# A change to a kernel

A Trainium2 kernel in raw Bass. Each change is traced through the code before it is run; then its result is given, and at the end why.

## The inputs

From the reference program:

~~~python
D_MODEL = 2048
BATCH = 1
SEQ = 256
DEPTH = 1
GLA_HEADS = 4
GLA_DK = 256
GLA_DV = 512
GLA_GATE_RANK = 16
GLA_GATE_TEMP = 16.0
GLA_CHUNK = 64
DSA_HEADS = 16
DSA_HEAD_DIM = 128
IDX_HEADS = 16
IDX_DIM = 64
DSA_TOPK = 256
DSA_QBLOCK = 128
MEM_LEN = 256
XATTN_HEADS = 4
XATTN_HEAD_DIM = D_MODEL // XATTN_HEADS
PEER_HEADS = 8
PEER_NKEYS = 128
PEER_NEXPERTS = PEER_NKEYS * PEER_NKEYS
PEER_KEY_DIM = 256
PEER_HALF = PEER_KEY_DIM // 2
PEER_TOPK = 16
PEER_BLOCK = 64
ROPE_THETA = 10000.0
RMS_EPS = 1e-6
IN_WIDTHS = (
    GLA_HEADS * GLA_DK,
    GLA_HEADS * GLA_DK,
    GLA_HEADS * GLA_DV,
    GLA_HEADS * GLA_DV,
    GLA_GATE_RANK,
    DSA_HEADS * DSA_HEAD_DIM,
    DSA_HEAD_DIM,
    DSA_HEAD_DIM,
    IDX_HEADS * IDX_DIM,
    IDX_DIM,
    IDX_HEADS,
    D_MODEL,
    D_MODEL,
)
IN_DIM = sum(IN_WIDTHS)
kernel_name = "hybrid_gla_dsa_peer_block"
_drawn_inputs = setup_inputs
def setup_inputs(seed: int = 0) -> dict:
    key = jax.random.key(seed)
    ks = jax.random.split(key, 24)
    f32 = jnp.float32
    D = D_MODEL
    L = DEPTH
    def nrm(k, shape, scale):
        return jax.random.normal(k, shape, f32) * scale
    def gain(k, shape):
        return 1.0 + 0.02 * jax.random.normal(k, shape, f32)
    return {
        "x": nrm(ks[0], (BATCH, SEQ, D), 1.0),
        "mem": nrm(ks[1], (BATCH, MEM_LEN, D), 1.0),
        "positions": jnp.broadcast_to(jnp.arange(SEQ, dtype=jnp.int32), (BATCH, SEQ)),
        "norm_mix_g": gain(ks[2], (L, D)),
        "w_in": nrm(ks[3], (L, D, IN_DIM), D ** -0.5),
        "gla_gate_w2": nrm(ks[4], (L, GLA_GATE_RANK, GLA_HEADS * GLA_DK), GLA_GATE_RANK ** -0.5),
        "gla_gate_b": nrm(ks[5], (L, GLA_HEADS * GLA_DK), 0.1),
        "gla_head_norm_g": gain(ks[6], (L, GLA_HEADS, GLA_DV)),
        "w_proj_gla": nrm(ks[7], (L, GLA_HEADS * GLA_DV, D), (GLA_HEADS * GLA_DV) ** -0.5),
        "w_proj_dsa": nrm(ks[8], (L, DSA_HEADS * DSA_HEAD_DIM, D), (DSA_HEADS * DSA_HEAD_DIM) ** -0.5),
        "w_out": nrm(ks[9], (L, D, D), D ** -0.5),
        "norm_x_g": gain(ks[10], (L, D)),
        "norm_mem_g": gain(ks[11], (L, D)),
        "w_xq": nrm(ks[12], (L, D, XATTN_HEADS * XATTN_HEAD_DIM), D ** -0.5),
        "w_xk": nrm(ks[13], (L, D, XATTN_HEADS * XATTN_HEAD_DIM), D ** -0.5),
        "w_xv": nrm(ks[14], (L, D, XATTN_HEADS * XATTN_HEAD_DIM), D ** -0.5),
        "w_xo": nrm(ks[15], (L, XATTN_HEADS * XATTN_HEAD_DIM, D), (XATTN_HEADS * XATTN_HEAD_DIM) ** -0.5),
        "norm_ffn_g": gain(ks[16], (L, D)),
        "peer_wq": nrm(ks[17], (L, D, PEER_HEADS * PEER_KEY_DIM), D ** -0.5),
        "peer_sub_keys": nrm(ks[18], (L, PEER_HEADS, 2, PEER_NKEYS, PEER_HALF), PEER_HALF ** -0.5),
        "peer_u": nrm(ks[19], (L, PEER_NEXPERTS, D), D ** -0.5),
        "peer_v": nrm(ks[20], (L, PEER_NEXPERTS, D), 0.5),
        "norm_final_g": gain(ks[21], (D,)),
    }
def setup_inputs(seed=0):
    import zlib
    import numpy as np
    out = dict(_drawn_inputs(seed))
    spreads = {}
    factors = {'gla_head_norm_g': 2.787,
     'norm_x_g': 4.819,
     'norm_mem_g': 3.886,
     'norm_final_g': 7.622,
     'norm_ffn_g': 5.867}
    for name, (base, spread) in spreads.items():
        noise = np.random.default_rng([zlib.crc32(name.encode()), seed]).standard_normal(out[name].shape)
        drawn = base * np.exp(spread * noise) if base else spread * noise
        out[name] = jnp.asarray(drawn.astype(out[name].dtype))
    for name, factor in factors.items():
        out[name] = (out[name] * factor).astype(out[name].dtype)
    return out
~~~

## The kernel

This version passes the check below. Parts that the changes do not touch are left out, as marked.

~~~python
from contextlib import ExitStack, contextmanager
import numpy as np
import concourse.bass as bass
from concourse import mybir
F32 = mybir.dt.float32
F32R = mybir.dt.float32r
BF16 = mybir.dt.bfloat16
I32 = mybir.dt.int32
U32 = mybir.dt.uint32
ALU = mybir.AluOpType
ACT = mybir.ActivationFunctionType
AX = mybir.AxisListType
P = 128
T = 256
TT = T // P
D = 2048
KT = D // P
# ... lines 18 to 21 left out
GLA_H, DK, DV, RANK = 4, 256, 512, 16
GATE_TEMP = 16.0
DSA_H, DH, IDX_H, IDX_D = 16, 128, 16, 64
TOPK = min(256, T // 4)
XH, XD = 4, D // 4
PEER_H, NKEYS, PTOP = 8, 128, 16
# ... lines 28 to 30 left out
VCOLS = D // 2
LATE = tuple(range(GROUPS - 4, GROUPS))
EARLY = LATE[0]
STEPS = 2 * NKEYS
PER_BATCH = 2 * BATCH
LATE_ROWS = 2 * PTOP * len(LATE)
LATE_ALONE = (1, 6, 11, 16, 21, 26, 31)
LATE_PAIRED = (33, 36, 38, 41, 43, 46, 48, 51, 53, 56, 58)
TILES_GROW = {48: 24}
ROWS_GROW = {len(LATE_ALONE): 8, 18: 16, 19: 16}
# ... lines 41 to 46 stand in the diff
COLS_KEPT = 4
COLS_ASIDE = 4
COLS_RINGED = 6
COLS_BY_VECTOR = 3
COLS = 6
# ... lines 52 to 54 left out
COL = {}
_at = 0
for _name, _w in (("g_q", GLA_H * DK), ("g_k", GLA_H * DK), ("g_v", GLA_H * DV), ("g_r", GLA_H * DV), ("g_low", RANK),
                  ("d_q", DSA_H * DH), ("d_k", DH), ("d_v", DH), ("i_q", IDX_H * IDX_D), ("i_k", IDX_D), ("i_w", IDX_H),
                  ("gate_a", D), ("gate_b", D)):
    COL[_name] = _at
# ... lines 61 to 79 left out
C_END = C_IOTA + NKEYS
# ... lines 81 to 90 left out
def constants():
# ... lines 92 to 94 left out
    for n, m in enumerate(LEVELS):
        c[:, C_MASK + n * P:C_MASK + (n + 1) * P] = (j // (2 * m) == i // (2 * m)) & (j % (2 * m) < m) & (i % (2 * m) >= m)
    for d, inv, sgn in ((DH, INV_D, SGN_D), (IDX_D, INV_I, SGN_I)):
# ... lines 98 to 102 left out
    c[:, C_IOTA:] = np.arange(NKEYS, dtype=np.float32)
# ... lines 104 to 106 left out
        self.eng, self.sem, self.apart, self.base, self.n = eng, sem, apart, 0, 0
# ... lines 108 to 111 left out
        for ins in steps:
# ... lines 113 to 137 left out
def hybrid_block(nc, a):
    ctx = ExitStack()
    sems = {}
    def sem(name):
        if name not in sems:
            sems[name] = ctx.enter_context(nc.semaphore(name))
        return sems[name]
    base = (nc.sbuf_base + 63) // 64 * 64
    K = 1024
    def sb(name, shape, at, dt=F32):
        return nc.alloc_sbuf_tensor_at("b_" + name, [P] + list(shape), dt, offset=base + int(at))[:]
    RAW, HI, LO, ACTV, ATTN, HT, SCR, MRG, WRK, SML = (0, 32 * K, 48 * K, 64 * K, 96 * K, 128 * K, 144 * K, 160 * K,
                                                       176 * K, 192 * K)
    raw = sb("raw", [2 * UQ, UK, CH], RAW)
# ... lines 152 to 157 left out
    hT = sb("hT", [KT, T], HT)
    scr = sb("scr", [KT, T], SCR)
    merged = sb("merged", [KT, T], MRG)
    xN = sb("xN", [TT, D], MRG)
    kcT = sb("kcT", [KT, T], MRG)
    vcN = sb("vcN", [TT, D], WRK)
    memN = sb("memN", [TT, D], SCR)
    memT = sb("memT", [KT, T], WRK)
    SMALLW = 3 * P + IDX_H + RANK
    ROWS = DH + IDX_H + RANK
    small_w = sb("small_w", [KT, SMALLW], ATTN)
    cos_d, sin_d, cos_i, sin_i = (sb(n, [T], WRK + k * K) for k, n in enumerate(("cos_d", "sin_d", "cos_i", "sin_i")))
    kiT = sb("kiT", [T], WRK + 4 * K)
    kdT = sb("kdT", [T], WRK + 5 * K)
    vdN = sb("vdN", [TT, DH], WRK + 6 * K)
# ... lines 173 to 176 left out
    idx_w = sb("idx_w", [TT, IDX_H], WRK + 14.5 * K)
# ... lines 178 to 201 left out
    hN = sb("hN", [TT, D], WRK)
    xnN = sb("xnN", [TT, D], HT)
    skN = sb("skN", [2 * PEER_H, P], MRG)
    skT = sb("skT", [2 * PEER_H, P], MRG + 8 * K)
    qp = sb("qp", [2, 2, T], MRG)
# ... lines 207 to 214 stand in the diff
    late_sum = sb("late_sum", [D], RAW + 64 * K)
    row_hot = sb("row_hot", [ROWS_HELD, UNIT, NKEYS], MRG)
    row_ahead = sb("row_ahead", [MADE_AHEAD, UNIT, NKEYS], SCR, BF16)
    col_ahead = [sb(f"col_ahead{n}", [UNIT, NKEYS], WRK + (8 + 2 * n) * K) for n in range(MADE_AHEAD - 4)]
    col_ring = sb("col_ring", [COLS, UNIT, NKEYS], MRG + 4 * K)
    oct_rows = sb("oct_rows", [ROWS_HELD, UNIT, NKEYS], MRG)
    oct_kept = sb("oct_kept", [COLS_KEPT, UNIT, NKEYS], SCR)
    oct_aside = sb("oct_aside", [COLS_ASIDE, UNIT, NKEYS], HT)
    oct_ring = sb("oct_ring", [COLS_RINGED, UNIT, NKEYS], MRG + 4 * K)
    e_hi = sb("e_hi", [2, BATCH, T], MRG, F32R)
    e_lo = sb("e_lo", [2, BATCH, T], MRG + 4 * K, F32R)
# ... lines 226 to 232 stand in the diff
    gains = sb("gains", [G_ROWS], s1 + K)
    g_low = sb("g_low", [T], s1 + K + 384)
    rstd = sb("rstd", [T], s1 + 2 * K + 384)
    masked = sb("masked", [TT, P], s1 + 3 * K + 384)
    sg = sb("sg", [2, 2, T], s1 + 4 * K + 384)
    low_rows = sb("low_rows", [TT, RANK], s1 + 5 * K + 384)
# ... lines 239 to 243 left out
    chosen = sb("chosen", [2, PTOP, PTOP], R + 2 * K)
# ... lines 245 to 247 left out
    tv = sb("tv", [2, PTOP], s0)
    ti = sb("ti", [2, PTOP], s0 + 128, U32)
    tif = sb("tif", [2, PTOP], s0 + 256)
    cv = sb("cv", [PTOP], s0 + 384)
    ci = sb("ci", [PTOP], s0 + 448, U32)
    cpart = sb("cpart", [2, PTOP], s0 + 512, U32)
    cpartf = sb("cpartf", [2, PTOP], s0 + 640)
# ... lines 255 to 259 left out
    stat = sb("stat", [8], s2 + 128)
# ... lines 261 to 267 left out
    assert SML + 4 * C_MASK + 4 * D <= s1 + 4 * K + 384
# ... lines 269 to 273 left out
    bank = [nc.alloc_psum_tensor(f"bank{n}", [P, 512], F32)[:] for n in range(8)]
# ... lines 275 to 285 left out
    def load_pair(sp, apart, p, sources):
        for c, (w, col) in enumerate(sources):
            rows = w.rearrange("(q k p) n -> q p k n", q=UQ, p=P)
            for q in range(UQ):
                apart(w_split, unit(p, c, q) - 2 * UQ + 1)
                sp.dma_start(raw[:, UQ * c + q], rows[q][:, :, bass.ds(col, CH)]).then_inc(w_landed[UQ * c + q], 16)
    def split_high(act, p, c, quarters=range(UQ)):
        for q in quarters:
            act.wait_ge(w_landed[UQ * c + q], p * 16 + 16)
            wait(act, units_used, unit(p, c, q) - UQ + 1)
            act.activation(w_hi[:, q], raw[:, UQ * c + q], ACT.Copy).then_inc(w_high, 1)
# ... lines 297 to 300 left out
    def multiply(pe, p, c, hi, lo, tokens_out=False, operand=None, behind=None):
        wait(pe, bank_free[c], p)
        for q in range(UQ):
# ... lines 304 to 306 left out
            for n in range(2):
                for k in range(UK):
                    kt = UK * q + k
                    for t, (x, w) in enumerate(((hi, w_hi), (lo, w_hi), (hi, w_lo))):
# ... lines 311 to 319 left out
    def multiply_twin(pe, p, c, both, tokens_out=False):
        wait(pe, bank_free[c], p)
        for q in range(UQ):
            pe.wait_ge(w_split, unit(p, c, q) + 1)
            for n in range(2):
                cols = slice(n * P, (n + 1) * P)
                for k in range(UK):
                    kt = UK * q + k
                    first, last = q == 0 and k == 0, q == UQ - 1 and k == UK - 1
                    if tokens_out:
                        wide = (both[:, 0, kt, cols], w_both[:, :, q, k, :])
                        rest = (both[:, 1, kt, cols], w_hi[:, q, k, :])
                    else:
                        wide = (w_hi[:, q, k, cols], both[:, :, kt, :])
                        rest = (w_lo[:, q, k, cols], both[:, 0, kt, :])
                    pe.matmul(twin[c][n], *wide, start=first, stop=False, skip_group_check=True)
# ... lines 336 to 353 left out
    def squares(act, src):
        for q in range(4):
            k = slice(4 * q, 4 * q + 4)
            act.activation(scr[:, k], src[:, k], ACT.Square).then_inc(sem("squares"), 1)
    def sum_tiles(dve, tag):
        dve.wait_ge(sem("squares"), NORMS[tag] + 4)
        dve.tensor_reduce(rstd, scr.rearrange("p k t -> p t k"), AX.X, ALU.add).then_inc(sem("tile_sums"), 1)
# ... lines 361 to 363 left out
    def norm_root(act, tag):
        act.wait_ge(sem("norm_sums"), nth(NORMS, tag) + 1)
        act.activation(rstd, bank[6][:, 0:T], ACT.Sqrt, scale=1.0 / D, bias=const(EPSC)).then_inc(sem("norm_root"), 1)
    def norm_scale(dve, link, tag, src, row, quarters=range(4)):
        for q in quarters:
            if tag == "x":
                factor = bank[6][:, 0:T]
            else:
                factor = rstd
                if q == 0:
                    dve.wait_ge(sem("norm_root"), nth(NORMS, tag) + 1)
                    link(dve.reciprocal(rstd, rstd))
# ... lines 376 to 381 left out
    def operand_high(act, tag, src, hi):
        for q in range(4):
            if tag in NORMED:
                normed(act, tag, q + 1)
            act.activation(hi[:, 4 * q:4 * q + 4], src[:, 4 * q:4 * q + 4], ACT.Copy).then_inc(sem("operand_high"), 1)
# ... lines 387 to 389 left out
    def operand_low(eng, tag, src, hi, lo, pool=False, quarters=range(4)):
        for q in quarters:
            if (q in LOW_BY_POOL[tag]) == pool:
                eng.wait_ge(sem("operand_high"), nth(OPERANDS, tag, 4) + q + 1)
                s = slice(4 * q, 4 * q + 4)
                eng.tensor_tensor(lo[:, s], src[:, s], hi[:, s].bitcast(F32), ALU.subtract
                                  ).then_inc(sem("operand_low_pool" if pool else "operand_low"), 1)
    def residual_high(act, i):
        act.wait_ge(bank_free[1], XO + i + 1)
        for k in range(4 * i, 4 * i + 4):
            ins = act.activation(att_hi[:, k], hT[:, k], ACT.Copy, scale=gains[:, G_FFN + k:G_FFN + k + 1])
# ... lines 401 to 414 left out
        before = nth(TURNED, tag, 8)
# ... lines 416 to 422 left out
    def copy_in(act, tag, dst, steps=range(8)):
        before = nth(TURNED, tag, 8)
        for j in steps:
            act.wait_ge(sem("turned_in"), before + j + 1)
            act.activation(dst[:, 2 * j:2 * j + 2], bank[2 + j % 4].rearrange("p (k t) -> p k t", k=2),
                           ACT.Copy).then_inc(sem("copied_in"), 1)
# ... lines 429 to 444 left out
    def make_oct_cols(eng, o, done):
        for m in range(UNIT):
            at = P + UNIT * o + m
            ins = eng.tensor_scalar(oct_cols(o)[:, m], consts[:, C_IOTA:], turned[:, 1, at:at + 1], None, ALU.is_equal)
        ins.then_inc(sem(done), 1)
    def places(count, first, grow):
        place, back = [], []
        size = first
        for n in range(count):
            size += n in grow
            place.append(n if n < first else size - 1 if n in grow else place[n - size])
# ... lines 456 to 461 stand in the diff
    def raw_half(n):
        return v_raw[tile_place[n // 2]][:, n % 2 * VCOLS:(n % 2 + 1) * VCOLS]
    def routes_in(g):
        extra = GROUPS - EARLY - 2
# ... lines 466 to 471 left out
    def late_at(n):
        ahead = LATE_ALONE + LATE_PAIRED
        first, rest = ahead[-1] + 2, LATE_ROWS - len(ahead)
# ... lines 475 to 477 left out
        return [m for m in range(len(ahead), LATE_ROWS) if first + span * (m - len(ahead)) // rest == n]
# ... lines 479 to 490 left out
    w_in = a["w_in"][0]
    def square(name):
        return a[name][0]
    block = ctx.enter_context(nc.Block())
    @block.sync
    def _(sp):
        apart = Apart(sp, w_split)
# ... lines 498 to 507 stand in the diff
            with sp.Fori(lo, hi) as i:
                load_pair(sp, apart, first + i, [(w, i * 2 * CH + col + c * CH) for c in range(2)])
        def gated(first, gate, w):
            with sp.Fori(0, 4) as i:
                load_pair(sp, apart, i * 2 + first, [(w_in, i * 2 * CH + COL[gate] + c * CH) for c in range(2)])
                load_pair(sp, apart, i * 2 + first + 1, [(w, i * 2 * CH + c * CH) for c in range(2)])
        stream(DQ, 0, 4, w_in, COL["d_q"])
        gated(GB, "gate_b", square("w_proj_dsa"))
        with sp.Fori(0, GLA_H) as h:
            load_pair(sp, apart, h * 3 + GL, [(w_in, h * DK + COL[n]) for n in ("g_q", "g_k")])
            load_pair(sp, apart, h * 3 + GL + 1, [(w_in, h * DV + COL["g_v"] + c * CH) for c in range(2)])
            load_pair(sp, apart, h * 3 + GL + 2, [(w_in, h * DV + COL["g_r"] + c * CH) for c in range(2)])
# ... lines 520 to 522 left out
        sp.wait_ge(sem("unit_spread"), HALF + 2 * (COLS_KEPT + COLS_ASIDE))
        sp.wait_ge(sem("seeded"), 1)
        v_rows = a["peer_v"][0]
        for j in range(NKEYS):
            if j == 2:
                sp.wait_ge(sem("unit_spread"), UNITS)
            if j in TILES_GROW:
                sp.wait_ge(sem("e_split"), TILES_GROW[j])
            elif j >= 3:
# ... lines 532 to 544 stand in the diff
        apart = Apart(pool, sem("keep_ready"))
        def drop_hidden(out, in_, fill, done):
            pool.affine_select(out=out[:, 0:P], in_=in_[:, 0:P], compare_op=ALU.is_ge, fill=fill, base=0,
                               pattern=[[-1, P]], channel_multiplier=1)
            pool.affine_select(out=out[:, P:3 * P], in_=in_[:, P:3 * P], compare_op=ALU.is_ge, fill=fill, base=P,
                               pattern=[[-1, T]], channel_multiplier=1).then_inc(done, 1)
        operand_low(pool, "x", scr, act_hi, act_lo, pool=True)
        pool.wait_ge(sem("idx_added"), IDX_H)
# ... lines 553 to 600 left out
        for m in range(LATE_ROWS):
# ... lines 602 to 604 left out
            elif m >= 1:
                pool.wait_ge(sem("late_used"), m - row_back[m] + 1)
# ... lines 607 to 611 left out
    def _(act):
        act.dma_start(consts, a["consts"]).then_inc(sem("consts_landed"), 16)
        for dst, src in ((gain_rows[G_MIX:G_X], a["norm_mix_g"][0].rearrange("(k p) -> k p", p=P)),
# ... lines 615 to 620 left out
            act.dma_start(dst, src).then_inc(sem("gains_landed"), 16)
        act.wait_ge(sem("ones_ready"), 1)
        act.activation(stat[:, 4:5], ones[:, 0:1], ACT.Sqrt)
        act.wait_ge(sem("consts_landed"), 16)
        act.activation(eps, const(EPSC), ACT.Copy)
        copy_in(act, "x", hT, range(5))
        act.wait_ge(sem("x_summed"), 1)
        act.activation(stat[:, 0:2], gsum[:, 0:2], ACT.Sqrt, scale=1.0 / D, bias=const(EPSC)).then_inc(sem("x_root"), 1)
        copy_in(act, "x", hT, range(5, 8))
        act.wait_ge(sem("gains_turned"), 1)
        act.activation(gains, bank[7][:, 0:G_ROWS], ACT.Copy).then_inc(sem("gains_ready"), 1)
        split_high(act, 0, 0)
        operand_high(act, "x", scr, act_hi)
        for n, tab in enumerate((sin_d, cos_d, sin_i, cos_i)):
            act.wait_ge(sem("angles"), n + 1)
            act.activation(tab, tab, ACT.Sin).then_inc(sem("tables"), 1)
        def swap_halves(src, w, done):
            for s in range(0, P, w):
                o = s ^ w
                ins = act.activation(swap[s:s + w, 0:src.shape[1]], src[o:o + w], ACT.Copy)
            ins.then_inc(done, 1)
        act.wait_ge(sem("small_done"), 3)
        operand_ready(act, "x")
        swap_halves(bank[2][:, 0:T].unsqueeze(1), IDX_D // 2, sem("small_swapped"))
        act.wait_ge(sem("small_roped"), 1)
        swap_halves(bank[3][:, 0:T].unsqueeze(1), DH // 2, sem("small_swapped"))
        rows = bank[4][:, 0:TT * ROWS].rearrange("p (t d) -> p t d", t=TT)
        act.activation(vdN, rows[:, :, 0:DH], ACT.Copy)
        act.activation(idx_w, rows[:, :, DH:DH + IDX_H], ACT.Copy, scale=IDX_H ** -0.5)
        act.activation(low_rows, rows[:, :, DH + IDX_H:], ACT.Copy).then_inc(sem("small_copied"), 1)
        def index_relu(s):
            for h in range(4 * s, 4 * s + 4):
                act.wait_ge(sem("idx_scored"), h + 1)
                wait(act, sem("idx_added"), h - 1)
                act.activation(relu[:, h % 2], bank[2 + h % 4][:, 0:3 * P], ACT.Relu, scale=IDX_D ** -0.5
                               ).then_inc(sem("idx_relued"), 1)
        def dsa_exp(j, par):
            for hh in range(2):
                n = 2 * par + hh
                act.wait_ge(sem("dsa_max"), j * 2 + hh + 1)
                for t, (lo, hi) in enumerate(((0, 1), (1, 3))):
# ... lines 662 to 664 left out
        def dsa_copy_turned(j, par):
            for hh in range(2):
                n = 2 * par + hh
                act.wait_ge(sem("dsa_turned"), j * 2 + hh + 1)
                act.activation(probs[:, n], bank[2 + n][:, 0:3 * P].rearrange("p (b t) -> p b t", b=3), ACT.Copy
                               ).then_inc(sem("dsa_probsT"), 1)
        def dsa_high(j):
            for hh in range(2):
                act.wait_ge(sem("dsa_out"), j * 2 + hh + 1)
                act.activation(att_hi[:, bass.ds(j * 2 + hh, 1)], bank[6 + hh][:, 0:T].unsqueeze(1), ACT.Copy
# ... lines 675 to 682 left out
        def swap_queries(p, c):
# ... lines 684 to 687 left out
            swap_halves(proj[c], (IDX_D if chunk_in(s, 0, FIRST_DQ - 1) and isinstance(s, int) else DH) // 2, sem("swapped"))
            if isinstance(s, int) and 1 <= s <= FIRST_DQ:
                index_relu(s - 1)
            if isinstance(s, int) and s == 1:
                act.wait_ge(sem("low_turned"), 1)
                act.activation(g_low[0:RANK], bank[7][0:RANK, 0:T], ACT.Copy).then_inc(sem("low_copied"), 1)
# ... lines 694 to 697 left out
        act.dma_start(w2[0:RANK], a["gla_gate_w2"][0]).then_inc(sem("w2_landed"), 16)
# ... lines 699 to 703 left out
        def gate_step(first, gate_evac=sigmoid_gate):
            def step(i):
                evacuating(act, split_high, i * 2 + first, gate_evac)
                evacuating(act, split_high, i * 2 + first + 1, nothing)
# ... lines 708 to 715 left out
        act.activation(ge, ge, ACT.Exp, scale=-1.0).then_inc(sem("gate_exp"), 1)
# ... lines 717 to 721 left out
        def gla_head(h):
            def level_decays(lo, hi):
                for lev in range(lo, hi):
# ... lines 725 to 728 left out
                    act.activation(e[:, :, 1], e[:, :, 1], ACT.Exp, scale=1.0 / GATE_TEMP).then_inc(sem("gla_decay"), 1)
            def evac_qk(p, c):
# ... lines 731 to 733 left out
                act.activation((qg, kg)[c], proj[c], ACT.Copy, scale=(DK ** -0.5, 1.0)[c]).then_inc(bank_free[c], 1)
            def evac_v(p, c):
                multiplied(act, p, c)
                act.activation(vg[:, :, c * CH:(c + 1) * CH], proj[c], ACT.Copy).then_inc(bank_free[c], 1)
# ... lines 738 to 756 left out
            act.activation(rstd, bank[5][:, 0:T], ACT.Sqrt, scale=1.0 / DV, bias=const(EPSC)).then_inc(sem("gla_root"), 1)
            act.wait_ge(sem("gla_gated"), h + 1)
            act.activation(att_hi[:, bass.ds(h * 4, 4)], onorm, ACT.Copy).then_inc(sem("gla_high"), 1)
# ... lines 760 to 823 left out
        for h in range(XH):
            def evac(p, c, h=h):
                multiplied(act, p, c)
                wait(act, sem("cross_scored"), h - 1)
                act.activation(qx[:, h % 2, 2 * c:2 * c + 2], proj[c], ACT.Copy).then_inc(bank_free[c], 1)
# ... lines 829 to 840 left out
        def turned_rows(i):
            for t in range(TT):
# ... lines 843 to 846 left out
                act.activation(hN[:, t, i * 512:(i + 1) * 512], b, ACT.Copy).then_inc(sem("h_rows"), 1)
# ... lines 848 to 860 left out
        def sims_out(j):
# ... lines 862 to 866 left out
            for t in range(TT):
                ins = act.activation(sims[:, t * PEER_H + j], view[:, :, t], ACT.Copy, scale=stat[:, 2 + t:3 + t])
            ins.then_inc(sem("sims_ready"), 1)
        def peer_out(j):
# ... lines 871 to 873 left out
            act.activation(qp[:, c], proj[c], ACT.Copy).then_inc(bank_free[c], 1)
        def peer_high(j, quarters):
            split_high(act, PQ + j // 2, j % 2, quarters)
        def gate_exp(g):
            act.wait_ge(sem("routed"), g + 1)
            act.activation(stat[:, 4:5], cv[:, 0:1], ACT.Copy, scale=-1.0).then_inc(sem("best_negated"), 1)
            act.wait_ge(sem("best_negated"), g + 1)
            act.activation(gates_all[:, g * PTOP:(g + 1) * PTOP], cv, ACT.Exp, bias=stat[:, 4:5],
                           accum_out=gate_sums[:, g:g + 1]).then_inc(sem("gate_exped"), 1)
        def copy_unit(u):
            act.wait_ge(sem("unit_spread"), u + 1)
            t, at = divmod(UNIT * u, P)
            act.activation(spread[:, t, :, at:at + UNIT], bank[u % 2].rearrange("p (i t) -> p i t", t=UNIT), ACT.Copy).then_inc(sem("spread_copied"), 1)
        apart_hot = Chain(act, sem("hot_step"), Apart(act, sem("consts_landed")))
        def distance(out, table, u):
            for k in range(UNIT):
                at = UNIT * u + k
                ins = act.activation(out[:, k], consts[:, C_IOTA:], ACT.Abs, scale=-1.0, bias=turned[:, table, at:at + 1])
            return ins
        def copy_octet(o):
            act.wait_ge(sem("unit_spread"), HALF + 2 * o + 2)
            for h in range(2):
                at = 2 * UNIT * o + UNIT * h
                act.activation(spread[:, 1, :, at:at + UNIT], bank[2 * (o % 2) + h].rearrange("p (i t) -> p i t", t=UNIT), ACT.Copy
                               ).then_inc(sem("spread_copied"), 1)
        def mark_unit(u):
# ... lines 900 to 903 left out
            act.activation(col_at(u), col_at(u), ACT.Relu, scale=-1.0, bias=1.0).then_inc(sem("cols_by_act"), 1)
            apart_hot(act.activation(row_ahead[:, u] if u < MADE_AHEAD else row, row, ACT.Relu, scale=-1.0, bias=1.0))
        def make_unit(u):
# ... lines 907 to 912 left out
            for k in range(UNIT):
                at = UNIT * u + k
                ins = act.activation(row[:, k], src[:, k], ACT.Copy, scale=turned[:, 2, at:at + 1])
# ... lines 916 to 918 left out
        def turn_over(n, tables):
            act.wait_ge(sem("tables_in_bank"), n + 1)
            lo, hi = tables
            act.activation(turned[:, lo:hi, 0:P], bank[0][:, 0:(hi - lo) * P].rearrange("p (n t) -> p n t", n=hi - lo), ACT.Copy
                           ).then_inc(sem("tables_turned"), 1)
            act.wait_ge(sem("tables_turned"), n + 1)
        def turn_over_octets(n, tables):
# ... lines 926 to 928 left out
            for h in range(2):
                part = slice(h * EARLY_PAIRS, (h + 1) * EARLY_PAIRS)
                ins = act.activation(turned[part, lo:hi, P:P + P // 2].rearrange("p n (o m) -> p n o m", m=UNIT),
                                     view[part, :, :, h], ACT.Copy)
# ... lines 933 to 937 left out
        def value_high(n):
            act.wait_ge(*landed(v_landed, tile_place, n // 2))
            if n >= 2:
                act.wait_ge(sem("v_high_used"), n - 1)
                act.wait_ge(sem("v_split"), n - 1)
            act.activation(v_hi[:, n % 2], raw_half(n), ACT.Copy).then_inc(sem("v_high"), 1)
        def weights_high(b):
            if b >= 2:
                act.wait_ge(sem("v_used"), PER_BATCH * (b - 1))
            hi, w = weights_of(b, e_hi)
            act.activation(hi, w, ACT.Copy).then_inc(sem("e_high"), 1)
# ... lines 949 to 952 left out
        act.activation(stat[:, 0:2], stat[:, 0:2], ACT.Sqrt, scale=1.0 / D, bias=const(EPSC)).then_inc(sem("row_root"), 1)
# ... lines 954 to 1000 left out
        for n in range(STEPS):
            value_high(n)
            if n % PER_BATCH == 2 and n // PER_BATCH + 1 < NKEYS // BATCH:
                weights_high(n // PER_BATCH + 1)
            for m in late_at(n - 2):
                if m % (2 * PTOP) == PTOP - 1:
                    act.wait_ge(sem("late_used"), m + 1)
                    act.activation(gelu, dots[:, 0:PTOP], ACT.Gelu_apprx_tanh).then_inc(sem("gelu_ready"), 1)
        for n in (0, 1, 4, 5, 2, 3, 6):
            act.wait_ge(sem("v_used"), 2 * NKEYS - 1 + n % 4 // 2)
            ins = act.activation(hN[:, n // 4, n % 4 * 512:(n % 4 + 1) * 512], bank[n], ACT.Square, accum_out=gsum[:, n:n + 1])
# ... lines 1012 to 1017 stand in the diff
        for half in range(2):
            pe.wait_ge(sem(f"x_landed{half}"), 16)
            turn_in(pe, "x", xN, range(4 * half, 4 * half + 4))
        pe.wait_ge(sem("gains_landed"), 16 * 7)
        pe.transpose(bank[7][:, 0:G_ROWS], gain_rows[0:G_ROWS], ident[0:G_ROWS, 0:G_ROWS]).then_inc(sem("gains_turned"), 1)
        pe.wait_ge(sem("x_scaled"), 1)
# ... lines 1024 to 1030 stand in the diff
            for k in range(KT):
                normed(pe, "x", k // 4 + 1)
                mm = pe.matmul(out, lhs(k), rhs(k), start=(k == 0), stop=(k == KT - 1))
# ... lines 1034 to 1039 stand in the diff
        mm.then_inc(sem("small_done"), 1)
        operand_ready(pe, "x")
        def index_scores(s):
            if s == 0:
                pe.wait_ge(sem("small_roped"), 2)
                pe.wait_ge(sem("small_copied"), 1)
                for t in range(TT):
                    mm = pe.transpose(bank[7][0:RANK, t * P:(t + 1) * P], low_rows[:, t], ident)
                mm.then_inc(sem("low_turned"), 1)
            pe.wait_ge(sem("roped"), s + 1)
            for h in range(4 * s, 4 * s + 4):
                wait(pe, sem("idx_relued"), h - 3)
                c, n, x = s % 2, h // 2 % 2, slice(IDX_D * (h % 2), IDX_D * (h % 2 + 1))
# ... lines 1053 to 1055 left out
        def dsa_logits(j, par):
            if isinstance(j, int) and j < 2:
                pe.wait_ge(sem("low_copied"), 1)
                pe.wait_ge(sem("idx_relued"), IDX_H)
# ... lines 1060 to 1102 left out
        def gated(first, lo, hi):
            def step(i):
                for c in range(2):
                    multiply(pe, i * 2 + first, c, act_hi, act_lo)
                for c in range(2):
                    project(i * 2 + first + 1, c)
            over(pe, lo, hi, step)
        pe.wait_ge(sem("w2_landed"), 16)
        for n in range(8):
            mm = pe.matmul(bank[2 + n // 2][:, (n % 2) * T:(n % 2 + 1) * T], w2[0:RANK, n * P:(n + 1) * P], g_low[0:RANK],
# ... lines 1113 to 1118 left out
        def gla_head(h):
            def scores(lo, hi):
                for lev in range(lo, hi):
# ... lines 1122 to 1126 left out
                    for blk in range(1 if lev == 0 else 2):
                        s = slice(blk * P, (blk + 1) * P)
# ... lines 1129 to 1174 left out
        def run(first, lo, hi, both, tokens_out=False):
            def step(i):
                for c in range(2):
                    multiply_twin(pe, i + first, c, both, tokens_out)
            over(pe, lo, hi, step)
# ... lines 1180 to 1305 left out
        def values(b, last=False):
            for n in range(4 * BATCH):
# ... lines 1308 to 1311 left out
                for parts, x, done in (((e_hi, e_lo), v_hi[:, v], "v_high_used"), ((e_hi,), v_lo[n % 4], "v_used")):
                    if done == "v_used":
                        pe.wait_ge(sem("v_split"), b * 4 * BATCH + n + 1)
# ... lines 1315 to 1320 left out
                    mm.then_inc(sem(done), 1)
# ... lines 1322 to 1341 left out
        pe.wait_ge(sem("late_used"), LATE_ROWS)
# ... lines 1343 to 1346 left out
    def _(dve):
        link = Chain(dve, sem("vector_step"), Apart(dve, sem("ones_ready")))
# ... lines 1349 to 1383 left out
        def rope(src, n, cos_t, sin_t, out, done, bank_done=None):
            wide = [P, n, T]
# ... lines 1386 to 1389 left out
            dve.tensor_tensor(out, rot[:, 0:n], swap[:, 0:n], ALU.add).then_inc(done, 1)
        dve.wait_ge(sem("small_swapped"), 1)
        rope(bank[2][:, 0:T].unsqueeze(1), 1, cos_i, sin_i, kiT.unsqueeze(1), sem("small_roped"))
        dve.wait_ge(sem("small_swapped"), 2)
        rope(bank[3][:, 0:T].unsqueeze(1), 1, cos_d, sin_d, kdT.unsqueeze(1), sem("small_roped"))
# ... lines 1395 to 1493 left out
        link(dve.scalar_tensor_tensor(out=gz.rearrange(flat), in0=gz.rearrange(flat), scalar=0.0, in1=ge.rearrange(flat),
                                      op0=ALU.min, op1=ALU.subtract))
# ... lines 1496 to 1503 left out
        def gla_head(h):
# ... lines 1505 to 1522 left out
            def levels_added(lo, hi):
                for lev in range(lo, hi):
# ... lines 1525 to 1529 left out
                    m = (mask(lev - 1) if lev < 8 else ident).unsqueeze(1).broadcast_to([P, 2, P])
# ... lines 1531 to 1536 left out
                    ins = dve.tensor_tensor(attn[:, 0:3:2], attn[:, 0:3:2], masked, ALU.add)
# ... lines 1538 to 1555 left out
            link(dve.reciprocal(rstd, rstd))
# ... lines 1557 to 1569 left out
        def merge_a(i):
            def evac(p, c):
# ... lines 1572 to 1574 left out
                dve.tensor_tensor(m, m, sg[:, c], ALU.add).then_inc(bank_free[c], 1)
# ... lines 1576 to 1591 left out
        def halves_added(done, c, out):
            dve.wait_ge(sem("half_copied"), done)
            for n in range(2):
                ins = dve.tensor_tensor(out(n), out(n), twin[c][n][:, 1], ALU.add)
            ins.then_inc(bank_free[c], 1)
        def residual_added(p, c, i):
            multiplied(dve, p, c)
            r = [hT[:, 4 * i + 2 * c + n] for n in range(2)]
            link(*[dve.tensor_tensor(r[n], r[n], twin[c][n][:, 1], ALU.add) for n in range(2)])
            for n in range(2):
                ins = dve.tensor_tensor(r[n], r[n], twin[c][n][:, 0], ALU.add)
# ... lines 1603 to 1627 left out
        def cross_probs(h):
            n = 2 * (h % 2)
            dve.wait_ge(sem("cross_exp"), h + 1)
            link(dve.reciprocal(prec[:, n:n + 2], psums[:, n:n + 2]))
# ... lines 1632 to 1634 left out
        def cross_low(h):
            dve.wait_ge(sem("cross_high"), h + 1)
            for n in range(2):
                o = slice(4 * h + 2 * n, 4 * h + 2 * n + 2)
# ... lines 1639 to 1656 left out
        def norm_rows(t):
            if t == 0:
                dve.wait_ge(sem("ffn_gain_landed"), 16 * TT)
            link(dve.scalar_tensor_tensor(out=xnN[:, t], in0=hN[:, t], scalar=stat[:, 2 + t:3 + t], in1=xnN[:, t], op0=ALU.mult,
                                          op1=ALU.mult))
        def top16(step, *rows):
            step(*[dve.max(v[:, 0:8], src) for v, i, src, rest in rows])
            step(*[dve.max_index(i[:, 0:8], v[:, 0:8], src) for v, i, src, rest in rows],
# ... lines 1665 to 1671 stand in the diff
            def step(*steps):
                link.put(*steps)
                between()
                link.settle()
            at = slice(g * PTOP, (g + 1) * PTOP)
            isel = isel_all[:, :, at] if g < EARLY else isel_late
# ... lines 1678 to 1689 stand in the diff
            dve.scalar_tensor_tensor(out=idx_all[:, at], in0=isel[:, 0], scalar=float(NKEYS), in1=isel[:, 1],
                                     op0=ALU.mult, op1=ALU.add).then_inc(sem("routed"), 1)
        def normalize(lo, hi):
            dve.wait_ge(sem("gate_exped"), hi)
            link(dve.reciprocal(gate_parts[:, lo:hi], gate_sums[:, lo:hi]))
            gates = gates_all[:, lo * PTOP:hi * PTOP].rearrange("p (g k) -> p g k", k=PTOP)
            parts = gate_parts[:, lo:hi].unsqueeze(2).broadcast_to([P, hi - lo, PTOP])
            link(dve.tensor_tensor(gates, gates, parts, ALU.mult))
        def dot_row(g, k):
            dve.wait_ge(*row_landed(g, k))
            u = u_ring[:, row_place_of(g, k)]
            dve.tensor_tensor_reduce(u, u, xnN[:, g // PEER_H], 1.0, 0.0, ALU.mult, ALU.add, dots[:, g * PTOP + k:g * PTOP + k + 1]
# ... lines 1702 to 1719 left out
        def weigh(lo, hi):
            dve.wait_ge(sem("gelu_ready"), 1 if lo == 0 else 2)
            at, twice = slice(lo * PTOP, hi * PTOP), slice(lo * PTOP + EARLY_PAIRS, hi * PTOP + EARLY_PAIRS)
# ... lines 1723 to 1725 left out
        def weigh_late(g):
            dve.wait_ge(sem("gelu_ready"), g - EARLY + 3)
            at = slice(g * PTOP, (g + 1) * PTOP)
            dve.tensor_tensor(w_all[:, at], gelu, gates_all[:, at], ALU.mult).then_inc(sem("weights_ready"), 1)
        def mark_octet_rows(o):
            dve.wait_ge(sem("unit_spread"), HALF + 2 * max(0, o - ROWS_HELD + 1))
            for m in range(UNIT):
                at = P + UNIT * o + m
                ins = dve.tensor_scalar(oct_rows[:, o % ROWS_HELD, m], consts[:, C_IOTA:], turned[:, 0, at:at + 1],
                                        turned[:, 2, at:at + 1], ALU.is_equal, ALU.mult)
            ins.then_inc(sem("rows_by_vector"), 1)
        def value_low(n):
# ... lines 1738 to 1740 left out
            if n >= 4:
                dve.wait_ge(sem("v_used"), n - 3)
            dve.tensor_tensor(v_lo[n % 4], raw_half(n), v_hi[:, n % 2].bitcast(F32), ALU.subtract).then_inc(sem("v_split"), 1)
# ... lines 1744 to 1747 left out
        def late_step(m):
# ... lines 1749 to 1754 left out
            if kind == 0:
                dve.tensor_tensor_reduce(row, row, xnN[:, 1], 1.0, 0.0, ALU.mult, ALU.add, dots[:, k:k + 1]
                                         ).then_inc(sem("late_used"), 1)
                return
            w = w_all[:, g * PTOP + k:g * PTOP + k + 1]
            dve.wait_ge(sem("late_used"), m)
            if m == PTOP:
                dve.wait_ge(sem("e_split"), 8)
                dve.tensor_scalar(late_sum, row, w, None, ALU.mult).then_inc(sem("late_used"), 1)
            else:
                dve.scalar_tensor_tensor(out=late_sum, in0=row, scalar=w, in1=late_sum, op0=ALU.mult, op1=ALU.add
                                         ).then_inc(sem("late_used"), 1)
# ... lines 1767 to 1779 left out
        dve.tensor_reduce(stat[:, 0:2], gsum.rearrange("p (t n) -> p t n", t=TT), AX.X, ALU.add).then_inc(sem("row_summed"), 1)
# ... lines 1781 to 1783 left out
        dve.reciprocal(stat[:, 2:4], stat[:, 0:2]).then_inc(sem("row_scaled"), 1)
# ... lines 1785 to 1794 left out
        done = 0
        for n in range(17, 32):
            peer_low(n)
            if n % 5:
                dot_row(0, done)
                done += 1
        norm_rows(1)
        group(0, done)
# ... lines 1803 to 1814 left out
                normalize(EARLY, GROUPS)
        weights_low(0)
        for n in range(STEPS):
            if n % PER_BATCH == 3 and n // PER_BATCH + 1 < NKEYS // BATCH:
                weights_low(n // PER_BATCH + 1)
# ... lines 1820 to 1825 stand in the diff
                                      gsum[:, 7:8]))
# ... lines 1827 to 1839 stand in the diff
_INS = ['x', 'mem', 'positions', 'norm_mix_g', 'w_in', 'gla_gate_w2', 'gla_gate_b', 'gla_head_norm_g', 'w_proj_gla',
        'w_proj_dsa', 'w_out', 'norm_x_g', 'norm_mem_g', 'w_xq', 'w_xk', 'w_xv', 'w_xo', 'norm_ffn_g', 'peer_wq',
        'peer_sub_keys', 'peer_u', 'peer_v', 'norm_final_g']
def kernel(**inputs):
    import concourse.bacc as bacc
# ... lines 1845 to 1849 left out
    args["out"] = nc.dram_tensor("out_0", (1, T, D), F32, kind="ExternalOutput").ap()
# ... lines 1851 to 1853 left out
~~~

## The check

Each version is built for the chip and then run in the instruction-level simulator with its race detector on. The run must end, and the outputs must be finite and agree with the reference within bounds. A version can fail by a data race, a semaphore race, a deadlock, NaN or inf, wrong values, a read of memory that it has not written, or a refusal by the build. The simulator fills memory that was never written with NaN and refuses most reads of bytes that still belong to an earlier tile.

## Change 1, to the kernel above

~~~diff
--- before.py
+++ after.py
@@ -41,6 +41,8 @@
 UNIT = 4
 UNITS = T // UNIT
 HALF = UNITS // 2
+FEW = PTOP // 2
+CANDS = PTOP + (PTOP - 1) * FEW
 EARLY_PAIRS = (EARLY - PEER_H) * PTOP
 assert 2 * EARLY_PAIRS == P
 OCTETS = HALF // 2
@@ -207,8 +209,9 @@
     sims = sb("sims", [GROUPS, 2, NKEYS], SCR)
     R = MRG + 4 * K
     sc2 = sb("sc2", [2, NKEYS], R + K)
-    cand = sb("cand", [PTOP, PTOP], R + 2 * K)
-    cand2 = sb("cand2", [PTOP, PTOP], R + 3 * K)
+    cand = sb("cand", [CANDS], R + 2 * K)
+    cand2 = sb("cand2", [CANDS], R + 3 * K)
+    in_first = sb("in_first", [PTOP], R + 4 * K - 128)
     u_ring = sb("u_ring", [RING, D], ACTV)
     spread = sb("spread", [TT, NKEYS, P], RAW)
     late_row = [sb(f"late_row{n}", [D], at) for n, at in enumerate((SML + 4 * C_MASK, RAW, RAW + 72 * K, RAW + 8 * K))]
@@ -226,7 +229,8 @@
     v_raw = [sb(f"v_raw{n}", [D], at) for n, at in enumerate((HT, WRK + 8 * K, MRG + 8 * K, RAW + 80 * K))]
     v_hi = sb("v_hi", [2, VCOLS], SCR, F32R)
     v_lo = [sb(f"v_lo{n}", [VCOLS], at, F32R) for n, at in enumerate((SCR + 8 * K, SCR + 12 * K, WRK, WRK + 4 * K))]
-    gfin = sb("gfin", [D], HT)
+    gfin = sb("gfin", [D], RAW + 72 * K)
+    gained = sb("gained", [4, 512], RAW)
     consts = sb("consts", [C_END], SML)
     s1 = SML + 4 * ((C_END + 7) // 8 * 8)
     ones = sb("ones", [T], s1)
@@ -456,6 +460,7 @@
             back.append(size)
         return place, back
     tile_place, tile_back = places(NKEYS, 3, TILES_GROW)
+    FIRST_OUT, LAST_OUT = (0, 1, 4, 5), (2, 3, 6, 7)
     row_place, row_back = places(LATE_ROWS, 1, ROWS_GROW)
     def landed(sems, place, n):
         return sems[place[n]], 16 * place[:n + 1].count(place[n])
@@ -498,10 +503,10 @@
         for half in range(2):
             d = slice(half * D // 2, (half + 1) * D // 2)
             sp.dma_start(xN[:, :, d], a["x"][0, :, d].rearrange("(t p) d -> p t d", p=P)).then_inc(sem(f"x_landed{half}"), 16)
-        for dst, name, w in ((0, "i_k", IDX_D), (IDX_D, "i_k", IDX_D), (P, "d_k", DH), (2 * P, "d_v", DH), (3 * P, "i_w", IDX_H),
-                             (3 * P + IDX_H, "g_low", RANK)):
+        for n, (dst, name, w) in enumerate(((0, "i_k", IDX_D), (IDX_D, "i_k", IDX_D), (P, "d_k", DH), (2 * P, "d_v", DH), (3 * P, "i_w", IDX_H),
+                             (3 * P + IDX_H, "g_low", RANK))):
             sp.dma_start(small_w[:, :, dst:dst + w],
-                         w_in[:, COL[name]:COL[name] + w].rearrange("(k p) n -> p k n", p=P)).then_inc(sem("small_landed"), 16)
+                         w_in[:, COL[name]:COL[name] + w].rearrange("(k p) n -> p k n", p=P)).then_inc(sem("small_keys_landed" if n < 3 else "small_rows_landed"), 16)
         for i in range(2):
             load_pair(sp, apart, IQ + i, [(w_in, COL["i_q"] + (2 * i + c) * CH) for c in range(2)])
         def stream(first, lo, hi, w, col=0):
@@ -532,13 +537,13 @@
                 sp.wait_ge(sem("v_split"), 2 * (j - tile_back[j]) + 2)
             where, count = landed(v_landed, tile_place, j)
             sp.dma_start(v_raw[tile_place[j]], v_rows[j * P:(j + 1) * P]).then_inc(where, 16)
-        sp.wait_ge(sem("v_split"), 2 * NKEYS)
+        sp.wait_ge(sem("late_used"), LATE_ROWS)
         sp.dma_start(gfin, a["norm_final_g"].partition_broadcast(P)).then_inc(sem("final_gain_landed"), 16)
-        for t in range(TT):
-            for n in range(4):
-                sp.wait_ge(sem("out_ready"), 4 * t + n + 1)
-                sp.dma_start(a["out"][0, t * P:(t + 1) * P, n * 512:(n + 1) * 512], hN[:, t, n * 512:(n + 1) * 512]
-                             ).then_inc(sem("out_stored"), 16)
+        for i in range(4):
+            for done, n in (("out_by_act", FIRST_OUT[i]), ("out_by_vector", LAST_OUT[i])):
+                t, c = n // 4, slice(n % 4 * 512, (n % 4 + 1) * 512)
+                sp.wait_ge(sem(done), i + 1)
+                sp.dma_start(a["out"][0, t * P:(t + 1) * P, c], hN[:, t, c]).then_inc(sem("out_stored"), 16)
         sp.wait_ge(sem("out_stored"), 16 * TT * 4)
     @block.gpsimd
     def _(pool):
@@ -1012,6 +1017,11 @@
         ins.then_inc(sem("out_squares"), 1)
         act.wait_ge(sem("out_summed"), 1)
         act.activation(stat[:, 6:8], stat[:, 6:8], ACT.Sqrt, scale=1.0 / D, bias=eps).then_inc(sem("out_root"), 1)
+        act.wait_ge(sem("out_gained"), 4)
+        act.wait_ge(sem("out_scale"), 1)
+        for i, n in enumerate(FIRST_OUT):
+            act.activation(hN[:, n // 4, n % 4 * 512:(n % 4 + 1) * 512], gained[:, i], ACT.Copy, scale=stat[:, n // 4:n // 4 + 1]
+                           ).then_inc(sem("out_by_act"), 1)
     @block.tensor
     def _(pe):
         pe.wait_ge(sem("consts_landed"), 16)
@@ -1024,7 +1034,7 @@
         for t in range(TT):
             mm = pe.matmul(bank[6][:, t * P:(t + 1) * P], ones[:, 0:P], masked[:, t], start=True, stop=True)
         mm.then_inc(sem("x_spread"), 1)
-        pe.wait_ge(sem("small_landed"), 16 * 6)
+        pe.wait_ge(sem("small_keys_landed"), 16 * 3)
         pe.wait_ge(sem("copied_in"), 8)
         pe.wait_ge(sem("gains_ready"), 1)
         def small(out, lhs, rhs):
@@ -1034,6 +1044,7 @@
             return mm
         small(bank[2][:, 0:T], lambda k: small_w[:, k, 0:P], lambda k: scr[:, k]).then_inc(sem("small_done"), 1)
         small(bank[3][:, 0:T], lambda k: small_w[:, k, P:2 * P], lambda k: scr[:, k]).then_inc(sem("small_done"), 1)
+        pe.wait_ge(sem("small_rows_landed"), 16 * 3)
         for t in range(TT):
             mm = small(bank[4][:, t * ROWS:(t + 1) * ROWS], lambda k: scr[:, k, t * P:(t + 1) * P],
                        lambda k: small_w[:, k, 2 * P:])
@@ -1665,7 +1676,7 @@
                  *[dve.match_replace(rest, v[:, 0:8], src, TAKEN) for v, i, src, rest in rows])
             step(*[dve.max(v[:, 8:16], rest) for v, i, src, rest in rows])
             step(*[dve.max_index(i[:, 8:16], v[:, 8:16], rest) for v, i, src, rest in rows])
-        wide = [P, PTOP, PTOP]
+        wide = [P, PTOP - 1, FEW]
         both = [P, 2, PTOP, PTOP]
         iota = consts[:, C_IOTA:C_IOTA + PTOP].unsqueeze(1).unsqueeze(1).broadcast_to(both)
         def route(g, between=lambda: None):
@@ -1678,12 +1689,17 @@
             top16(step, *[(tv[:, s], ti[:, s], sims[:, g, s], sc2[:, s]) for s in range(2)])
             wait(dve, sem("gate_exped"), g)
             step(dve.tensor_copy(tif, ti),
-                 dve.tensor_tensor(cand, tv[:, 0].unsqueeze(2).broadcast_to(wide), tv[:, 1].unsqueeze(1).broadcast_to(wide),
-                                   ALU.add))
-            top16(step, (cv, ci, cand.rearrange("p a b -> p (a b)"), cand2.rearrange("p a b -> p (a b)")))
-            step(dve.tensor_scalar(cpart[:, 0], ci, 4, None, ALU.logical_shift_right),
-                 dve.tensor_scalar(cpart[:, 1], ci, PTOP - 1, None, ALU.bitwise_and))
+                 dve.tensor_scalar(cand[:, 0:PTOP], tv[:, 1], tv[:, 0, 0:1], None, ALU.add),
+                 dve.tensor_tensor(cand[:, PTOP:].rearrange("p (a b) -> p a b", b=FEW),
+                                   tv[:, 0, 1:].unsqueeze(2).broadcast_to(wide),
+                                   tv[:, 1, 0:FEW].unsqueeze(1).broadcast_to(wide), ALU.add))
+            top16(step, (cv, ci, cand, cand2))
+            step(dve.tensor_scalar(cpart[:, 0], ci, 3, None, ALU.logical_shift_right),
+                 dve.tensor_scalar(cpart[:, 1], ci, FEW - 1, None, ALU.bitwise_and))
             step(dve.tensor_copy(cpartf, cpart))
+            step(dve.tensor_scalar(in_first, cpartf[:, 0], 1.0, float(FEW), ALU.is_equal, ALU.mult))
+            step(dve.tensor_tensor(cpartf[:, 1], cpartf[:, 1], in_first, ALU.add),
+                 dve.tensor_scalar(cpartf[:, 0], cpartf[:, 0], -1.0, 0.0, ALU.add, ALU.max))
             step(dve.tensor_tensor(chosen, cpartf.unsqueeze(3).broadcast_to(both), iota, ALU.is_equal))
             step(dve.tensor_tensor(chosen, chosen, tif.unsqueeze(2).broadcast_to(both), ALU.mult))
             step(dve.tensor_reduce(isel, chosen, AX.X, ALU.add))
@@ -1820,6 +1836,10 @@
             value_low(n)
             for m in late_at(n):
                 late_step(m)
+        dve.wait_ge(sem("final_gain_landed"), 16)
+        dve.wait_ge(sem("v_used"), 2 * NKEYS - 1)
+        for i, n in enumerate(FIRST_OUT):
+            dve.tensor_tensor(gained[:, i], bank[n], gfin[:, n % 4 * 512:(n % 4 + 1) * 512], ALU.mult).then_inc(sem("out_gained"), 1)
         dve.wait_ge(sem("v_used"), 2 * NKEYS)
         link(dve.tensor_copy(hN[:, 1, 3 * 512:], bank[7]))
         link(dve.tensor_tensor_reduce(hN[:, 1, 3 * 512:], hN[:, 1, 3 * 512:], hN[:, 1, 3 * 512:], 1.0, 0.0, ALU.mult, ALU.add,
@@ -1827,13 +1847,12 @@
         dve.wait_ge(sem("out_squares"), 1)
         dve.tensor_reduce(stat[:, 6:8], gsum.rearrange("p (t n) -> p t n", t=TT), AX.X, ALU.add).then_inc(sem("out_summed"), 1)
         dve.wait_ge(sem("out_root"), 1)
-        link(dve.reciprocal(stat[:, 0:2], stat[:, 6:8]))
-        dve.wait_ge(sem("final_gain_landed"), 16)
-        for t in range(TT):
-            for n in range(4):
-                c = slice(n * 512, (n + 1) * 512)
-                dve.scalar_tensor_tensor(out=hN[:, t, c], in0=bank[4 * t + n], scalar=stat[:, t:t + 1], in1=gfin[:, c],
-                                         op0=ALU.mult, op1=ALU.mult).then_inc(sem("out_ready"), 1)
+        dve.reciprocal(stat[:, 0:2], stat[:, 6:8]).then_inc(sem("out_scale"), 1)
+        dve.wait_ge(sem("out_scale"), 1)
+        for n in LAST_OUT:
+            c = slice(n % 4 * 512, (n % 4 + 1) * 512)
+            dve.scalar_tensor_tensor(out=hN[:, n // 4, c], in0=bank[n], scalar=stat[:, n // 4:n // 4 + 1], in1=gfin[:, c],
+                                     op0=ALU.mult, op1=ALU.mult).then_inc(sem("out_by_vector"), 1)
     ctx.close()
 DSA_PER = 14
 GLA_PER = 8
~~~

### Trace

**Step 1. The diff in order.**
- Constants: `FEW` = 8, `CANDS` = 16 + 15·8 = 136.
- `cand` and `cand2` become flat [136] at R+2K and R+3K. `in_first` [16] is new at R+4K-128.
- `gfin` moves from HT to RAW+72K. `gained` [4, 512] is new at RAW.
- `FIRST_OUT` and `LAST_OUT` are bank lists.
- SP: `small_landed` splits into `small_keys_landed` and `small_rows_landed`. The `gfin` load now waits on `late_used`. Stores wait on `out_by_act` and `out_by_vector`.
- ACT: four scaled copies from `gained` into `hN`.
- PE: two waits replace one.
- DVE: `route` uses pruned candidates and two more steps. Four products of banks 0, 1, 4, 5 go into `gained`. `out_scale` is new, and the last loop covers only banks 2, 3, 6, 7.

**Step 2. Do the smaller tables fit?** `cand` is 544 bytes, R+2048..R+2592. `cand2` is R+3072..R+3616. `in_first` is R+3968..R+4032. These three are disjoint. `chosen` is 2·16·16·4 = 2048 bytes at R+2K, so it covers `in_first`. The last reader of `in_first` is the step that adds it to `cpartf[:, 1]`. `chosen` is first written in the next step, and `step` puts, then settles. In the next group `in_first` is rewritten many steps after the `tensor_reduce` that read `chosen`. The overlap is closed by `link.settle()`.

**Step 3. Does pruning lose a winner?** Both score lists are sorted descending. Pair (i, j) has (i+1)(j+1) - 1 others at least as large, so only (i+1)(j+1) ≤ 16 matters. Row 0 needs 16 columns and has them. Row 1 needs 8, and every later row needs fewer. Eight columns for rows 1 to 15 are enough.

**Step 4. Is the index decoded properly?**
- ci = 5: shift 0, low 5, flag 0; row max(-1, 0) = 0, column 5.
- ci = 13: shift 1, low 5, flag 8; row 0, column 13.
- ci = 16: shift 2, low 0; row 1, column 0.
- ci = 75: shift 9, low 3; row 8, column 3, and 16 + 7·8 + 3 = 75.
- ci = 135: shift 16, low 7; row 15, column 7.

The flag is computed from `cpartf[:, 0]` one settled step before that column is decremented. The two operations of the following step touch separate halves of `cpartf`. The decoding holds.

**Step 5. Shapes and operands of `route`.** `tv[:, 0, 1:]` is [P, 15], broadcast to [P, 15, 8]. `tv[:, 1, 0:FEW]` is [P, 8], broadcast likewise. The output is 120 elements seen as 15 by 8. The scalar form takes `tv[:, 0, 0:1]`, a [P, 1] fp32 pointer, which the Vector engine accepts. Bit operations stay on U32 tables. `between()` now runs 16 times per route instead of 14. Its callers are left out, so what the two extra calls do cannot be followed.

**Step 6. The small weights.** The first three DMAs (n = 0, 1, 2) cover columns 0..255 and add 48 to `small_keys_landed`. The first two products read `small_w` columns 0:P and P:2P. The other three DMAs cover columns from 2P and add 48 to `small_rows_landed`, awaited before `small_w[:, k, 2 * P:]`. Each wait is for a full total, so no partial DMA count can satisfy it. No printed wait on the old name remains.

**Step 7. Is RAW+72K free for `gfin`?** `spread` starts at RAW, with 512 bytes per key, so RAW+72K is t = 1, keys 16..31. `late_row[2]` also lives there; its growth entry waits for `e_split` 16, matching 32 keys at two per batch. SP now waits `late_used` ≥ `LATE_ROWS` = 2·16·4 = 128, when all row reads have finished. `late_sum` occupies RAW+64K..72K, and `v_raw[3]` begins at RAW+80K. `gfin` is exactly 8 KiB between them. Dropping the `v_split` wait is sound because `gfin` left HT.

**Step 8. Is RAW free for `gained`?** It is 4·512·4 = 8 KiB, the place of `late_row[1]` and of `spread` keys 0..15, t = 0. DVE first waits `final_gain_landed`, which follows `late_used` 128. The pool's reuse of that place waited for `e_split` 8. Both former uses are therefore ordered ahead.

**Step 9. Can the tail deadlock?** SP reaches the gain load after the value tiles. DVE finishes the late steps inside its loop, before it waits for the gain. PE's `v_used` 255 does not depend on `gained`. ACT waits `out_summed`, then `out_gained` 4, already issued by DVE earlier, then `out_scale` 1. Stores alternate: ACT block 0 goes to bank 0, vector block 0 to bank 2, and finally banks 5 and 7. Each producer's counter reaches 4, and `out_stored` totals 128 = 16·2·4. No cycle appears.

**Step 10. Are the first four banks complete at 255?** Half 0 of the last tile covers columns 0..1023, which are banks 0, 1 for t = 0 and 4, 5 for t = 1. The earlier ACT loop uses `2 * NKEYS - 1 + n % 4 // 2`, so banks 0, 1, 4, 5 are read at 255. DVE waits for the same count. The late matmul lines are left out, but these banks are already read at that count.

**Step 11. Do ACT and DVE meet in one bank?** ACT squares banks 0, 1, 4, 5 after `v_used` 255. DVE multiplies banks 0, 1, 4, 5 after the same count and the gain. Nothing printed orders those reads. Formerly DVE read them only after `out_squares`. The Trainium skill, in "PSUM — Partial Sum Buffer", says ScalarE and VectorE reads on the same bank and quadrant at once raise `PSUM_COLLISION` and can return wrong data. This is a real chip hazard and stays open. Both accesses are reads, so no value depends on their order in the access-order sense. It becomes a failure here only if the detector counts read pairs, which the printed text does not settle.

**Step 12. The `hN` writes.** ACT rewrites squares it wrote itself, after `out_summed`. DVE writes blocks 2, 3, 6 after `out_squares`, whose increment is on ACT's last square, and the ACT queue is strict FIFO. Block 7 was DVE's own and linked. The late DVE reads of banks 2, 3, 6, 7 run beside ACT reads of SBUF only.

**Step 13. Scalars and operand rules.** `stat[:, 0:2]` is written by the reciprocal, and `out_scale` is awaited by both ACT and DVE before use. Each new product has one PSUM and one SBUF input, within VectorE's limit of one PSUM tensor input. Multiplying gain before scale changes rounding only.

**Step 14. Weighing.** Arithmetic, space, counters and reuse all close. The riskiest new access is DVE's read of bank 0 beside ACT's square. Completed data is closed by `dve.wait_ge(sem("v_used"), 2 * NKEYS - 1)`, but the bank sharing is not closed. A read-with-read pair is likely to be tolerated by a detector of conflicting accesses, so the forecast is a pass, with a bank conflict as the main alternative.

Verdict before the run: it passes the check (chance of passing: 69 in 100).

### Result

The version failed with a data race.

~~~text
PsumBankConflict: PSUM bank conflict (core 0): Activation READ(bank0) and the earlier DVE READ(bank0) both use PSUM bank 0, partitions 0-31, and nothing orders them: the earlier instruction is DVE instruction #2610 and engine Activation is only synchronized with DVE instructions through #2608.
Prior Instruction I-20915 : DVE TensorTensor wait:S[v_used]>=255 out=[dt.float32@b_gained_141_set:[[2048, 128], [1, 512]]] in=[dt.float32@bank0_set:[[512, 128], [1, 512]], dt.float32@b_gfin_140_set:[[2048, 128], [1, 512]]] op=AluOpType.mult  update:S[out_gained]++1
Current Instruction I-6987 : ACT Activation wait:S[v_used]>=255 out=[dt.float32@b_hN_101_set:[[4096, 128], [1, 512]], dt.float32@b_gsum_168_set:[[8, 128], [1, 1]]] in=[dt.float32@bank0_set:[[512, 128], [1, 512]], 0, 1, 0] func=ActivationFunctionType.Square 
~~~

## Trying a fix

Step 11 found this fault: the Vector product, DVE #2610 into `gained`, and the ACT `Square` both read bank 0 after `v_used` 255, and ACT is synchronized only through #2608. A repair can order each first-half product after the square of the same bank.

~~~diff
--- before.py
+++ after.py
@@ -1015,4 +1015,6 @@
             act.wait_ge(sem("v_used"), 2 * NKEYS - 1 + n % 4 // 2)
             ins = act.activation(hN[:, n // 4, n % 4 * 512:(n % 4 + 1) * 512], bank[n], ACT.Square, accum_out=gsum[:, n:n + 1])
+            if n in FIRST_OUT:
+                ins.then_inc(sem("out_squares"), 1)
         ins.then_inc(sem("out_squares"), 1)
         act.wait_ge(sem("out_summed"), 1)
@@ -1840,4 +1842,5 @@
         dve.wait_ge(sem("v_used"), 2 * NKEYS - 1)
         for i, n in enumerate(FIRST_OUT):
+            dve.wait_ge(sem("out_squares"), i + 1)
             dve.tensor_tensor(gained[:, i], bank[n], gfin[:, n % 4 * 512:(n % 4 + 1) * 512], ALU.mult).then_inc(sem("out_gained"), 1)
         dve.wait_ge(sem("v_used"), 2 * NKEYS)
@@ -1845,5 +1848,5 @@
         link(dve.tensor_tensor_reduce(hN[:, 1, 3 * 512:], hN[:, 1, 3 * 512:], hN[:, 1, 3 * 512:], 1.0, 0.0, ALU.mult, ALU.add,
                                       gsum[:, 7:8]))
-        dve.wait_ge(sem("out_squares"), 1)
+        dve.wait_ge(sem("out_squares"), len(FIRST_OUT) + 1)
         dve.tensor_reduce(stat[:, 6:8], gsum.rearrange("p (t n) -> p t n", t=TT), AX.X, ALU.add).then_inc(sem("out_summed"), 1)
         dve.wait_ge(sem("out_root"), 1)
~~~

ACT squares banks 0, 1, 4, 5 in the order of `FIRST_OUT`, so counts 1 to 4 of `out_squares` release the matching products. The square of bank 6 makes the count 5, which now guards the sum. The squares wait for nothing that the products supply, so no cycle arises, and no semaphore is added. The main remaining risk is a second fault in the moved `gfin` or `gained`, or in left-out lines. Chance of passing: 86 in 100.

The patched version passed the check.

The run confirms that the four first-half products now come after the squares of the same banks and that no further fault shows; the patched version was not run on a chip. The patch cures the fault. Each product waits only for its own bank's square, so the change's early products stay, and only the overlap of two reads of one bank is given up. The later wait for 5 keeps the sum after all ACT squares.

## Why change 1 failed

The deciding rule is in the message and in the Trainium skill's "PSUM — Partial Sum Buffer": two engines may not use one bank and quadrant at once, reads against reads included. Before the change, `dve.wait_ge(sem("out_squares"), 1)`, which follows ACT's last square, stood ahead of every output product. By that page a chip is exposed too: `PSUM_COLLISION`, status 1004, with colliding readers mostly getting wrong data.

The trace in hindsight. Step 11 found the exact pair and the right rule, then set it aside: "It becomes a failure here only if the detector counts read pairs, which the printed text does not settle." The check's list names a data race and does not mention banks, but the page the step cited says such a conflict includes two reads, so the open pair should have decided the forecast. Step 14 then assumed that "a read-with-read pair is likely to be tolerated by a detector of conflicting accesses". The bank rule is about simultaneous use, so unchanged memory is no defence.

Comparing the two waits, both for `v_used` 255, with the former position after `out_squares` would have pointed to this failure before the run.

Of the other steps, the deciding counts in Steps 1, 5, 7 and 9 hold: 136 candidates, 16 calls of `between()`, the 8 KiB gap for `gfin`, and the 128 of `out_stored`.

To carry over. When a change moves one engine's PSUM read ahead of a semaphore that followed another engine's reads of the same banks, look for a wait between the two readers of each bank and quadrant. A shared wait on the matmul's count orders neither reader against the other, and two reads by different engines already conflict where they can overlap in time.
